# A change to a kernel

A Trainium2 kernel in raw Bass. Each change is traced through the code before it is run; then its result is given, and at the end why.

## The inputs

From the reference program:

~~~python
D_MODEL = 1024
BATCH = 1
SEQ = 1024
DEPTH = 1
DEC_BATCH = 8
DEC_SEQ = 8
PAST_LEN = 2048
PAGE_SIZE = 128
HEAD_DIM = 64
N_HEADS = 8
N_KV_HEADS = 2
ATTN_WIDTH = N_HEADS * HEAD_DIM
KV_WIDTH = N_KV_HEADS * HEAD_DIM
ROPE_DIM = HEAD_DIM // 4
ROPE_THETA = 500000.0
IDX_HEADS = 8
IDX_DIM = 64
TOPK_MAX = 256
QBLK = 128
POOL_WIDTH = D_MODEL - ATTN_WIDTH
POOL_WINDOWS = (2, 4, 8, 16)
POOL_GROUP = POOL_WIDTH // len(POOL_WINDOWS)
POOL_STATE = max(POOL_WINDOWS) - 1
MIX_WIDTH = POOL_WIDTH + ATTN_WIDTH
IN_SPLITS = (POOL_WIDTH, ATTN_WIDTH, KV_WIDTH, KV_WIDTH, IDX_HEADS * IDX_DIM, IDX_DIM, IDX_HEADS)
IN_WIDTH = POOL_WIDTH + ATTN_WIDTH + 2 * KV_WIDTH + IDX_HEADS * IDX_DIM + IDX_DIM + IDX_HEADS
N_GROUPS = 4
EXPERTS_PER_GROUP = 8
N_EXPERTS = N_GROUPS * EXPERTS_PER_GROUP
EXPERT_TOPK = 2
EXPERT_HIDDEN = 256
MOE_BLOCK = 128
NORM_EPS = 1e-6
kernel_name = 'hybrid_pool_dsa_hmoe_step'
_drawn_inputs = setup_inputs
def setup_inputs(seed: int = 0) -> dict:
    key = jax.random.key(seed)
    ks = jax.random.split(key, 24)
    n_pages = PAST_LEN // PAGE_SIZE
    n_pool = (DEC_BATCH * n_pages * 5) // 4
    f32 = jnp.float32
    nrm = lambda k, shape, s: jax.random.normal(k, shape, f32) * s
    page_table = jax.random.permutation(ks[6], n_pool)[:DEC_BATCH * n_pages].reshape(DEC_BATCH, n_pages).astype(jnp.int32)
    return {
        'x_prompt': nrm(ks[0], (BATCH, SEQ, D_MODEL), 1.0),
        'x_sample': nrm(ks[1], (DEC_BATCH, DEC_SEQ, D_MODEL), 1.0),
        'cache_k': nrm(ks[2], (DEPTH, n_pool, PAGE_SIZE, N_KV_HEADS, HEAD_DIM), 1.0),
        'cache_v': nrm(ks[3], (DEPTH, n_pool, PAGE_SIZE, N_KV_HEADS, HEAD_DIM), 1.0),
        'cache_idx_k': nrm(ks[4], (DEPTH, n_pool, PAGE_SIZE, IDX_DIM), 1.0),
        'state_pool': nrm(ks[5], (DEPTH, DEC_BATCH, POOL_STATE, POOL_WIDTH), 1.0),
        'page_table': page_table,
        'norm_mix_g': 1.0 + nrm(ks[7], (DEPTH, D_MODEL), 0.05),
        'w_in': nrm(ks[8], (DEPTH, D_MODEL, IN_WIDTH), D_MODEL ** -0.5),
        'pool_w': nrm(ks[9], (DEPTH, len(POOL_WINDOWS), POOL_GROUP, POOL_GROUP), POOL_GROUP ** -0.5),
        'pool_scale': 1.0 + nrm(ks[10], (DEPTH, POOL_WIDTH), 0.1),
        'w_out': nrm(ks[11], (DEPTH, MIX_WIDTH, D_MODEL), MIX_WIDTH ** -0.5),
        'norm_ffn_g': 1.0 + nrm(ks[12], (DEPTH, D_MODEL), 0.05),
        'router_group_w': nrm(ks[13], (DEPTH, D_MODEL, N_GROUPS), D_MODEL ** -0.5),
        'router_group_b': nrm(ks[14], (DEPTH, N_GROUPS), 0.01),
        'router_expert_w': nrm(ks[15], (DEPTH, D_MODEL, N_EXPERTS), D_MODEL ** -0.5),
        'router_expert_b': nrm(ks[16], (DEPTH, N_EXPERTS), 0.01),
        'expert_w_gate': nrm(ks[17], (DEPTH, N_EXPERTS, D_MODEL, EXPERT_HIDDEN), D_MODEL ** -0.5),
        'expert_w_up': nrm(ks[18], (DEPTH, N_EXPERTS, D_MODEL, EXPERT_HIDDEN), D_MODEL ** -0.5),
        'expert_w_down': nrm(ks[19], (DEPTH, N_EXPERTS, EXPERT_HIDDEN, D_MODEL), EXPERT_HIDDEN ** -0.5),
        'final_norm_g': 1.0 + nrm(ks[20], (D_MODEL,), 0.05),
    }
def setup_inputs(seed=0):
    import zlib
    import numpy as np
    out = dict(_drawn_inputs(seed))
    spreads = {}
    factors = {'router_group_b': 3.865, 'router_expert_b': 3.827}
    for name, (base, spread) in spreads.items():
        noise = np.random.default_rng([zlib.crc32(name.encode()), seed]).standard_normal(out[name].shape)
        drawn = base * np.exp(spread * noise) if base else spread * noise
        out[name] = __import__('jax').numpy.asarray(drawn.astype(out[name].dtype))
    for name, factor in factors.items():
        out[name] = (out[name] * factor).astype(out[name].dtype)
    return out
~~~

## The kernel

This version passes the check below. Parts that the changes do not touch are left out, as marked.

~~~python
from contextlib import ExitStack
import numpy as np
import concourse.bass as bass
from concourse import mybir
F32 = mybir.dt.float32
BF16 = mybir.dt.bfloat16
U32 = mybir.dt.uint32
I32 = mybir.dt.int32
ALU = mybir.AluOpType
ACT = mybir.ActivationFunctionType
AX = mybir.AxisListType
P = 128
D = 1024
KC = D // P
SEQ = 1024
NT = SEQ // P
SB, ST = 8, 8
SR = SB * ST
NTOK = SEQ + SR
TILES = NT + 1
PAST, PAGE = 2048, 128
NPG = PAST // PAGE
SLOTS = PAST // P
LS = PAST + ST
HD, NH, NKV = 64, 8, 2
GH = NH // NKV
ROPE = 16
TOPK = 256
NIN = 1864
CU, CQ, CK, CV, CQI, CKI, CWI = 0, 512, 1024, 1152, 1280, 1792, 1856
WINDOWS = (2, 4, 8, 16)
HALO = 15
# ... lines 33 to 39 stand in the diff
EPS = 1e-6
SCALE = HD ** -0.5
BIG = 1e30
ITERS = 26
EARLY = {7: 10, 8: 12}
ZS = 20
ORDER = [NT] + list(range(NT))
CC = {}
_at = 0
for _n, _w in (("ident", P), ("dmask", P), ("tri", P), ("ones", P), ("cos", TILES * ROPE), ("sin", TILES * ROPE),
               ("pinv", 4 * 16), ("iota", NE), ("tailmask", ST), ("diag", ST), ("tokid", TILES), ("pmod", 1), ("eps", 1), ("z", 1)):
    CC[_n] = (_at, _at + _w)
    _at += _w
NCONST = _at
def constants():
    c = np.zeros((P, NCONST), np.float32)
    def put(name, a):
        lo, hi = CC[name]
        a = np.asarray(a, np.float32)
        c[:a.shape[0], lo:hi] = a.reshape(a.shape[0], -1)
    r = np.arange(P)
    put("ident", np.eye(P))
    put("dmask", np.where(r[None, :] <= r[:, None], 0.0, -BIG))
    put("tri", (r[:, None] < r[None, :]))
    put("ones", np.ones((P, P)))
    half = ROPE // 2
    inv = np.power(np.float32(500000.0), -np.arange(half, dtype=np.float32) / np.float32(half)).astype(np.float32)
    pos = np.zeros((TILES, P), np.float32)
    pos[:NT] = np.arange(SEQ).reshape(NT, P)
    pos[NT, :SR] = PAST + np.arange(SR) % ST
    ang = (pos[:, :, None] * inv).astype(np.float32)
    co, si = np.cos(ang), np.sin(ang)
    put("cos", np.concatenate([co, co], -1).transpose(1, 0, 2))
    put("sin", np.concatenate([-si, si], -1).transpose(1, 0, 2))
    put("pinv", np.tile(np.stack([1.0 / np.minimum(np.arange(16) + 1, w) for w in WINDOWS]).reshape(1, -1), (P, 1)))
    put("iota", np.tile(np.arange(NE)[None], (P, 1)))
    rs = np.arange(SR)
    put("tailmask", np.where(np.arange(ST)[None] <= (rs % ST)[:, None], 0.0, -BIG))
    put("diag", ((rs % ST)[:, None] == np.arange(ST)[None]))
    tok = np.arange(TILES)[None] * P + r[:, None]
    put("tokid", np.minimum(tok, NTOK - 1))
    put("pmod", (r % (P // NPG))[:, None])
    put("eps", np.full((P, 1), EPS))
    s = np.zeros((SR, SB, NH, ST), np.float32)
    for b in range(SB):
        for t in range(ST):
            s[b * ST + t, b, :, t] = 1.0
    return c, s.reshape(SR, SB * SR)
def mask_at(i):
    return P * (i * (i + 1) // 2)
def program(nc, x_prompt, x_sample, cache_k, cache_v, cache_idx_k, state_pool, page_table, norm_mix_g, w_in,
            pool_w, pool_scale, w_out, norm_ffn_g, router_group_w, router_group_b, router_expert_w,
            router_expert_b, expert_w_gate, expert_w_up, expert_w_down, final_norm_g, const_table, head_select,
            y_prompt, y_sample, k_prompt, v_prompt, idx_k_prompt, pool_prompt,
            k_sample, v_sample, idx_k_sample, pool_sample):
    ctx = ExitStack()
    with ctx:
        def sem(name):
            return ctx.enter_context(nc.semaphore(name))
        TOTAL = 53200
        mem = ctx.enter_context(nc.sbuf_tensor("mem", [P, TOTAL], F32))
        ps = ctx.enter_context(nc.psum_tensor("ps", [P, 8, 512], F32))
        at = [0]
        def cut(n, shape=None, dt=F32):
            lo = at[0]
            at[0] += n
            assert at[0] <= TOTAL, at[0]
            v = mem[:, lo:lo + n]
            if dt is not F32:
                v = v.bitcast(dt)
            if shape:
                names = "abcd"[:len(shape)]
                v = v.rearrange(f"p ({' '.join(names)}) -> p {' '.join(names)}", **dict(zip(names, shape)))
            return v
        con = cut(NCONST)
        selb = cut(SB * SR // 2, (SB, SR), BF16)
        stat = cut(256)
        gb = cut(D)
        psc = cut(4)
        early = at[0]
        qT = cut(4 * NTOK, (4, NTOK))
        kiT = cut(NTOK)
        kT = cut(NTOK)
        V = cut(TILES * P, (TILES, P))
        mix_at = at[0]
        mixP = cut(4 * NTOK, (4, NTOK))
# ... lines 126 to 167 left out
        zslots = cut(NBLK * 16, None, I32)
# ... lines 169 to 172 left out
        x2 = cut(2 * D, (2, D))
        x2T = cut(D, (KC, P))
        Osb = cut(512)
        mixA = cut(512, (4, P))
        at[0] = region
        mixS = cut(4 * SR, (4, SR))
        Os = cut(P)
        KTs = cut(LS)
        Ps = cut(LS)
        PTs = cut((SLOTS + 1) * SR, (SLOTS + 1, SR))
        Kin = [SC[:, 0:2048].rearrange("p (s d) -> p s d", d=P), cut(2048, (SLOTS, P))]
        Vin = [SC[:, 2048:4096].rearrange("p (s d) -> p s d", d=P), cut(2048, (SLOTS, P))]
        Vnew = rl[:, :, :].rearrange("p a n -> p (a n)")[0:ST, :].rearrange("t (b n) -> t b n", b=SB)
        assert at[0] <= TOTAL
        at[0] = early
        wgu, wdn = [], []
        for start, end in ((early, mix_at), (mask_at_word, rl_end)):
            at[0] = start
            wgu.append(cut(2 * KC * HID, (2, KC, HID)))
            wdn.append(cut(2 * D, (2, D)))
            assert at[0] <= end
        at[0] = persistent + 1400
        xg = cut(2 * D, (2, D))
        xgT = cut(2 * KC * CAP, (2, KC, CAP))
        sg = cut(2 * 2 * CAP, (2, 2 * CAP))
        hT = cut(2 * 2 * CAP, (2, 2, CAP))
        assert at[0] <= TOTAL
        at[0] = mix_at
        ob = cut(2 * D, (2, D))
        assert at[0] <= mask_at_word
        at[0] = early
        o1 = cut(2 * D, (2, D))
        o2 = cut(2 * D, (2, D))
        hc = cut(2 * D, (2, D))
        yc = cut(2 * D, (2, D))
        sq = cut(D)
        def const(name, rows=P):
            lo, hi = CC[name]
            return con[0:rows, lo:hi]
        def ident(n):
            return con[0:n, CC["ident"][0]:CC["ident"][0] + n]
        def cs(name, i, rows):
            lo = CC[name][0] + i * ROPE
            return con[0:rows, lo:lo + ROPE]
        def rows(i):
            return SR if i == NT else P
        ssq, std, rstd = stat[:, 0:9], stat[:, 9:18], stat[:, 18:27]
        lo_, hi_, mid_, midh_ = (stat[:, 30 + 7 * j:37 + 7 * j] for j in range(4))
        cnt_, t1_, t2_, need_ = (stat[:, 219 + 7 * j:226 + 7 * j] for j in range(4))
        mx, nb = stat[:, 60:68], stat[:, 68:76]
        esum, einv = stat[:, 76:92], stat[:, 92:108]
        ssq2, std2, rstd2 = stat[:, 108:117], stat[:, 117:126], stat[:, 126:135]
        wsc = stat[0:SR, 135:143]
        pt_i = stat[:, 143:151].bitcast(I32)
        pidx = stat[:, 151:159].bitcast(U32)
        smx, snb, sesum, seinv = (stat[0:SR, 160 + 8 * j:168 + 8 * j] for j in range(4))
        ssq3, std3, rstd3 = stat[:, 192:201], stat[:, 201:210], stat[:, 210:219]
        rt_at = [0]
        def rcut(n, dt=F32):
            rt_at[0] += n
            v = rt[:, rt_at[0] - n:rt_at[0]]
            return v if dt is F32 else v.bitcast(dt)
        bias36 = rcut(36)
        L = rcut(36)
        G8 = rcut(8)
        gm8, gi8 = rcut(8), rcut(8, U32)
        E32 = rcut(NE)
        em8, ei8 = rcut(8), rcut(8, U32)
        r1 = rcut(8)
        gexp = rcut(4)
        oh4 = rcut(4)
        OH = rcut(2 * NE).rearrange("p (k e) -> p k e", k=2)
        A = rcut(NE)
        ASUM = rcut(NE)
        rkt = rcut(NE)
        RK = rcut(2 * TILES).rearrange("p (i k) -> p i k", k=2)
        EF = rcut(2 * TILES).rearrange("p (i k) -> p i k", k=2)
        CW = rcut(2 * TILES).rearrange("p (i k) -> p i k", k=2)
        dest = rcut(2 * TILES, U32).rearrange("p (i k) -> p i k", k=2)
        cntE, ovE, ovS, ovX, ovT = (rcut(NE) for _ in range(5))
# ... lines 253 to 258 stand in the diff
        slot_tok = rcut(NBLK, U32)
        assert rt_at[0] <= 1400
        def scv(i):
            lo = mask_at(i) - mask_at(2)
            return SC[:, lo:lo + P * (i + 1)]
        def maskv(i):
            return mask[:, mask_at(i):mask_at(i) + P * (i + 1)]
        def bank(b, r=P, n=512):
            return ps[0:r, b, 0:n]
        def rowsof(ap, i):
            return ap[0][i * P:(i + 1) * P] if i < NT else ap[1]
        x_rows = (x_prompt[0], x_sample.rearrange("b t d -> (b t) d"))
        k_rows = (k_prompt[0, 0].rearrange("t g d -> t (g d)"), k_sample[0].rearrange("b t g d -> (b t) (g d)"))
        v_rows = (v_prompt[0, 0].rearrange("t g d -> t (g d)"), v_sample[0].rearrange("b t g d -> (b t) (g d)"))
        ik_rows = (idx_k_prompt[0, 0], idx_k_sample[0].rearrange("b t d -> (b t) d"))
        y_rows = (y_prompt[0], y_sample.rearrange("b t d -> (b t) d"))
# ... lines 275 to 281 stand in the diff
        up_k = expert_w_up[0].rearrange("e (p c) n -> e p c n", c=KC)
        down_k = expert_w_down[0].rearrange("e (c p) n -> e p c n", c=2)
        SPP = PAGE // SLOTS
        ci_rows = cache_idx_k[0].rearrange("n (c s) d -> (n c) (s d)", c=SPP)
        ck_rows = cache_k[0].rearrange("n (c s) g d -> (n c) (s g d)", c=SPP)
        cv_rows = cache_v[0].rearrange("n (c s) g d -> (n c) (s g d)", c=SPP)
        PART = {"T0": 0, "T1": 1, "U": 2, "Q": 3, "QI": 4, "KV": 5, "S0": 6, "S1": 7}
        order = [("T0", "state"), ("T0", ("x", 0)), ("T1", ("x", 0))]
        score_steps = {}
        m = 0
        for n in range(TILES + 1):
            if n < TILES:
                order += [(q, n) for q in ("U", "Q", "KV", "QI")]
            if n + 1 < TILES:
                order += [("T0", ("x", n + 1)), ("T1", ("x", n + 1))]
            if n:
                order += [("T0", ("q", n - 1)), ("T1", ("qi", n - 1)), ("T0", ("k", n - 1)), ("T1", ("pool", n - 1))]
                if n - 1 in (0, TILES - 1):
                    order += [("T0", ("u", n - 1))]
                i = ORDER[n - 1]
                score_steps[n - 1] = []
                if 2 <= i < NT:
                    for lo in range(0, P * (i + 1), 512):
                        for h in range(NH):
                            score_steps[n - 1].append((m, lo, min(512, P * (i + 1) - lo), h))
                            order += [(f"S{m % 2}", ("s", m))]
                            m += 1
        n_scores = m
        P2A = {"ACC": 0, "TR": 5, "PS0": 6, "PS1": 7}
        orderA = [("TR", (0, 0)), ("TR", (0, 1))]
        for b in range(SB):
            orderA += [(f"PS{(5 * b + q) % 2}", (b, q)) for q in range(5)]
            if b + 1 < SB:
                orderA += [("TR", (b + 1, 0)), ("TR", (b + 1, 1))]
        orderA += [("ACC", 0)]
        P2B = {"A0": 0, "A1": 2, "PT0": 4, "PT1": 5, "O": 6, "M": 7}
        def tail_tasks(i):
            return ([("OT", i)] if i < NT else []) + [("OP", i, 0), ("OP", i, 1), ("XR", i, 0), ("XR", i, 1), ("LG", i), ("RK", i)]
        def step(kind, idx):
            return [(kind,) + divmod(idx, NH)] if idx < NT * NH else []
        tasks = step("S", 0) + step("S", 1) + step("S", 2) + step("T", 0)
        for i in range(NT):
            rest = tail_tasks(i - 1) if i else []
            for h in range(NH):
                tasks += step("S", i * NH + h + 3)
                if h >= 1 and rest:
                    tasks.append(rest.pop(0))
                tasks += step("T", i * NH + h + 1) + [("V", i, h)]
            assert not rest
        tasks += tail_tasks(NT - 1)
        orderB = []
        npt = 0
        pt_use = {}
        for t in tasks + tail_tasks(NT):
            if t[0] == "S":
                orderB.append((f"A{t[2] % 2}", t))
            elif t[0] == "T":
                for c in range(0, t[1] + 1, 4):
                    pt_use[t + (c,)] = npt % 2
                    orderB.append((f"PT{npt % 2}", t + (c,)))
                    npt += 1
            elif t[0] == "V":
                if t[2] == 0:
                    orderB.append(("O", ("V", t[1])))
            else:
                orderB.append(("M", t))
        orderB.append(("M", "count"))
        P2C = {"SS": 0, "TK0": 5, "TK1": 6, "PV": 7}
        orderC = []
        ntk = 0
        tk_use = {}
        def tk(key):
            nonlocal ntk
            tk_use[key] = ntk % 2
            orderC.append((f"TK{ntk % 2}", key))
            ntk += 1
        def tks(kind, b):
            for c in range({"k": 4, "p": 3, "o": 1}[kind]):
                tk((kind, b, c))
        tks("k", 0)
# ... lines 362 to 420 left out
        toki_ready, slots_cleared, dest_ready, slots_out, slots_in = (
            sem("toki_ready"), sem("slots_cleared"), sem("dest_ready"), sem("slots_out"), sem("slots_in"))
# ... lines 423 to 553 left out
        def _(pool):
            steps = [0]
            def link(ins):
                steps[0] += 1
                ins.then_inc(pool_step, 1)
                pool.wait_ge(pool_step, steps[0])
# ... lines 560 to 567 left out
            pool.tensor_copy(mask[:, 0:P], const("dmask")).then_inc(init_done, 1)
            pool.tensor_copy(mask[:, 2 * P:3 * P], const("dmask")).then_inc(init_done, 1)
# ... lines 570 to 573 left out
            def rope(n):
# ... lines 575 to 584 left out
                link(pool.tensor_tensor(z[:, :, 0:ROPE], rt1[0:r], rt2[0:r], ALU.add))
# ... lines 586 to 592 left out
            def pooling(n):
# ... lines 594 to 610 left out
                link(pool.tensor_tensor(cutv(sa, g4, 1, T), cutv(u, g4, 1, T), cutv(u, g4, 0, T - 1), ALU.add))
                g3 = slice(1, 4)
                link(pool.tensor_tensor(cutv(sb_, g3, 3, T), cutv(sa, g3, 3, T), cutv(sa, g3, 1, T - 2), ALU.add))
                g2 = slice(2, 4)
                link(pool.tensor_tensor(cutv(sa, g2, 7, T), cutv(sb_, g2, 7, T), cutv(sb_, g2, 3, T - 4), ALU.add))
                link(pool.tensor_tensor(cutv(sb_, 3, 15, T), cutv(sa, 3, 15, T), cutv(sa, 3, 7, T - 8), ALU.add))
# ... lines 617 to 636 left out
            for n in range(TILES):
# ... lines 638 to 641 left out
                if n == 0:
                    pool.wait_ge(pt_in, 16 * SPP)
                    pool.tensor_scalar(pidx, pt_i, float(SPP), const("pmod")[:, 0:1], ALU.mult, ALU.add).then_inc(pidx_ready, 1)
# ... lines 645 to 649 left out
            for b in range(SB):
                link(pool.tensor_scalar(WS[0:SR, b, b * ST:(b + 1) * ST], const("diag", SR), wsc[:, b:b + 1], None, ALU.mult))
            for g in range(NKV):
                q0 = qT[HD * g:HD * (g + 1), :, SEQ:NTOK].rearrange("p h (b t) -> p b h t", b=SB)
# ... lines 654 to 659 left out
            zero = zslots[:, 0:NBLK * CAP // P * 16]
            link(pool.memset(zslots, 0))
            pool.dma_start(slot_dram[0:NBLK * CAP].rearrange("(p c) k -> p (c k)", p=P), zero).then_inc(slots_cleared, 16)
            per = OVB * CAP * D // (P * 512)
            pool.dma_start(eo_dram[NE * CAP:NBLK * CAP, :].rearrange("(p c) n -> p (c n)", p=P).rearrange("p (c n) -> p c n", c=per),
# ... lines 665 to 673 left out
            def scatter(i):
                r = rows(i)
                pool.wait_ge(first_ready, i + 1)
                for k in range(2):
                    pool.indirect_dma_start(slot_dram, bass.IndirectOffsetOnAxis(ap=first[0:r, i, k:k + 1], axis=0),
# ... lines 679 to 696 left out
            pool.dma_start(slot_tok[0:CAP, 0:NE].bitcast(I32), slot_dram[0:NE * CAP, 0:1].rearrange("(c p) k -> p (c k)", p=CAP),
# ... lines 698 to 711 left out
            with pool.If(some > 0):
                for i in range(TILES):
                    r = rows(i)
                    for k in range(2):
                        pool.indirect_dma_start(slot_dram, bass.IndirectOffsetOnAxis(ap=dest[0:r, i, k:k + 1], axis=0),
                                                toki[0:r, i, :], None).then_inc(ov_slots, 16)
                pool.wait_ge(ov_slots, 16 * 2 * TILES)
                pool.dma_start(slot_tok[0:CAP, NE:NBLK].bitcast(I32),
                               slot_dram[NE * CAP:NBLK * CAP, 0:1].rearrange("(c p) k -> p (c k)", p=CAP),
# ... lines 721 to 740 left out
        def _(pe):
# ... lines 742 to 914 left out
            def tail(t):
                kind, i = t[0], t[1]
# ... lines 917 to 919 left out
                if kind == "OT":
# ... lines 921 to 923 left out
                elif kind == "OP":
# ... lines 925 to 935 left out
                elif kind == "XR":
# ... lines 937 to 940 left out
                elif kind == "LG":
# ... lines 942 to 946 left out
                elif kind == "RK":
                    pe.wait_ge(A_ready, i + 1)
                    mm(ps[0:r, 7, 0:NE], const("tri")[0:r, 0:r], A[0:r, :], start=True, stop=False)
                    ins = mm(ps[0:r, 7, 0:NE], const("ones")[:, 0:r], ASUM[:, :], start=False, stop=True)
# ... lines 951 to 1033 left out
            mm(ps[:, 7, 0:NE], const("ones"), ASUM[:, :], start=True, stop=True).then_inc(filled["2bM"], 1)
# ... lines 1035 to 1111 left out
        def _(act):
# ... lines 1113 to 1117 left out
            def root(n):
                r = rows(ORDER[n])
                act.wait_ge(ssq_ready, n + 1)
                fn(std[0:r, n:n + 1], ssq[0:r, n:n + 1], ACT.Sqrt, scale=1.0 / D, bias=const("eps", r)).then_inc(std_ready, 1)
# ... lines 1122 to 1245 left out
            def tail(t):
                kind, i = t[0], t[1]
                r, s = rows(i), i % 2
                if kind == "OT":
                    take(act, "2b", "M", t)
                    copy(mixA[:, :, :], four(ps[:, 7, :], P)).then_inc(emptied["2bM"], 1)
                elif kind == "OP" and t[2] == 1:
# ... lines 1253 to 1258 left out
                    fn(std2[0:r, i:i + 1], ssq2[0:r, i:i + 1], ACT.Sqrt, scale=1.0 / D, bias=const("eps", r)).then_inc(std2_ready, 1)
                elif kind == "XR":
                    take(act, "2b", "M", t)
                    copy(x2T[:, 4 * t[2]:4 * t[2] + 4, 0:r], four(ps[:, 7, :], r)).then_inc(emptied["2bM"], 1)
                elif kind == "LG":
# ... lines 1264 to 1266 left out
            for t in tasks:
                kind, i = t[0], t[1]
                if kind == "S":
# ... lines 1270 to 1274 left out
                elif kind == "T":
# ... lines 1276 to 1283 left out
                elif kind != "V":
# ... lines 1285 to 1385 left out
            for i in range(TILES):
# ... lines 1387 to 1392 left out
                fn(std3[0:r, i:i + 1], ssq3[0:r, i:i + 1], ACT.Sqrt, scale=1.0 / D, bias=const("eps", r)).then_inc(std3_ready, 1)
        @block.vector
        def _(dve):
            v = nc.vector
            steps = [0]
            def link(ins):
                steps[0] += 1
                ins.then_inc(dve_step, 1)
                dve.wait_ge(dve_step, steps[0])
            def inv_rms(n):
# ... lines 1403 to 1405 left out
                v.tensor_tensor_reduce(out=junk[0:r, 0:D], in0=x, in1=x, scale=1.0, scalar=0.0, op0=ALU.mult, op1=ALU.add,
# ... lines 1407 to 1409 left out
            def add_scores(n):
                i = ORDER[n]
                sc = scv(i)
                for m, lo, w, h in score_steps[n]:
# ... lines 1414 to 1417 left out
                    else:
                        dve.wait_ge(score_added, m)
                        v.scalar_tensor_tensor(out=dst, in0=src, scalar=wt, in1=dst, op0=ALU.mult, op1=ALU.add).then_inc(score_added, 1)
                dve.wait_ge(score_added, score_steps[n][-1][0] + 1)
            def bound(group, c0):
                R, cols = group[0][2], slice(c0, c0 + len(group))
                lo, hi, mid, midh = (x[0:R, cols] for x in (lo_, hi_, mid_, midh_))
                for a, (sc, w, _, lastmask, _, _) in enumerate(group):
# ... lines 1426 to 1428 left out
                    ins = v.tensor_tensor(sc[:, w - k:w], sc[:, w - k:w], lastmask, ALU.add)
# ... lines 1430 to 1432 left out
                link(v.tensor_tensor(mid, lo, hi, ALU.add))
                link(v.tensor_scalar(midh, mid, 0.5, None, ALU.mult))
            def halve(group, c0, base):
# ... lines 1436 to 1440 left out
                    k[0] += 1
                    ins.then_inc(dve_step, 1)
                    dve.wait_ge(dve_step, base + k[0])
                for a, (sc, w, _, _, _, bufs) in enumerate(group):
                    if a >= 3:
                        dve.wait_ge(dve_step, base + (a - 2))
                    v.tensor_scalar(bufs[a % 3][0:R, 0:w], sc, mid[:, a:a + 1], None, ALU.is_ge, ALU.add,
                                    accum_out=cnt[:, a:a + 1]).then_inc(dve_step, 1)
                k[0] = n
                dve.wait_ge(dve_step, base + n)
                v.tensor_scalar(t1, cnt, float(TOPK), -2 * BIG, ALU.is_lt, ALU.mult)
                lnk(v.tensor_scalar(t2, cnt, float(TOPK), 2 * BIG, ALU.is_ge, ALU.mult))
                v.tensor_tensor(t1, t1, midh, ALU.add)
                lnk(v.tensor_tensor(t2, t2, midh, ALU.add))
                v.tensor_tensor(lo, lo, t1, ALU.max)
                lnk(v.tensor_tensor(hi, hi, t2, ALU.min))
                lnk(v.tensor_tensor(mid, lo, hi, ALU.add))
                v.tensor_scalar(midh, mid, 0.5, None, ALU.mult)
                return k[0]
            def unhalve(group, c0):
                R, cols = group[0][2], slice(c0, c0 + len(group))
                v.tensor_scalar(lo_[0:R, cols], lo_[0:R, cols], 2.0, None, ALU.mult)
                link(v.tensor_scalar(hi_[0:R, cols], hi_[0:R, cols], 2.0, None, ALU.mult))
            def admit(entry, c):
                sc, w, R, _, out, (_, G, T) = entry
                g, t, nd = G[0:R, 0:w], T[0:R, 0:w], need_[0:R, c:c + 1]
                link(v.tensor_scalar(g, sc, hi_[0:R, c:c + 1], None, ALU.is_gt, ALU.add, accum_out=nd))
                v.tensor_scalar(nd, nd, -1.0, float(TOPK), ALU.mult, ALU.add)
                link(v.scalar_tensor_tensor(out=t, in0=sc, scalar=lo_[0:R, c:c + 1], in1=g, op0=ALU.is_ge, op1=ALU.subtract))
                yield
                link(v.tensor_tensor_scan(sc, t, t, 0.0, ALU.add, ALU.max))
                yield
                link(v.scalar_tensor_tensor(out=t, in0=sc, scalar=nd, in1=t, op0=ALU.is_le, op1=ALU.mult))
                yield
                link(v.scalar_tensor_tensor(out=t, in0=t, scalar=-1.0, in1=g, op0=ALU.add, op1=ALU.add))
                yield
                link(v.tensor_scalar(out, t, BIG, None, ALU.mult))
            def prompt_group(tiles):
                return [(scv(i), P * (i + 1), P, const("dmask"), maskv(i), (junk, selG, selT)) for i in tiles]
            def halvings(group, c0, times):
                base, per = steps[0], len(group) + 4
                with dve.Fori(0, times // 2) as it:
                    halve(group, c0, it * (2 * per) + base)
                    assert halve(group, c0, it * (2 * per) + (base + per)) == per
                steps[0] += per * times
            def admit_group(group, c0):
                unhalve(group, c0)
                for a, entry in enumerate(group):
                    for _ in admit(entry, c0 + a):
                        pass
            def select_samples():
                group = [(SCs[0:SR, :], LS, SR, const("tailmask", SR), smask[0:SR, :], (sJ, sG, sT))]
                bound(group, 6)
                yield
                for _ in range(ITERS):
                    steps[0] += halve(group, 6, steps[0])
                    yield
                unhalve(group, 6)
                yield from admit(group[0], 6)
                dve.nop().then_inc(smask_ready, 1)
            inv_rms(0)
            inv_rms(1)
            near, far = prompt_group((2, 3, 4)), prompt_group((5, 6, 7))
            for n in range(TILES + 1):
                if n + 2 < TILES:
                    inv_rms(n + 2)
                if n == TILES - 2:
                    bound(near, 0)
                if n in EARLY:
                    halvings(near, 0, EARLY[n])
                if n and score_steps[n - 1]:
                    add_scores(n - 1)
            dve.drain().then_inc(phase1, 1)
            halvings(near, 0, ITERS - sum(EARLY.values()))
            bound(far, 3)
            halvings(far, 3, ITERS)
            take(dve, "2a", "TR", (SB - 1, 1))
            admit_group(near, 0)
            admit_group(far, 3)
            dve.nop().then_inc(masks_ready, 1)
# ... lines 1521 to 1526 stand in the diff
            link(v.memset(EF[:, :, :], 0.0))
            dve.wait_ge(init_done, 6)
            def route(i):
                r = rows(i)
                v.tensor_tensor(L[0:r, :], ps[0:r, 7, 0:36], bias36[0:r, :], ALU.add).then_inc(emptied["2bM"], 1)
                copied(dve, "2b", "M", ("LG", i))
                link(v.tensor_copy(G8[0:r, 0:NG], L[0:r, 0:NG]))
                link(v.max(gm8[0:r, :], G8[0:r, :]))
                link(v.max_index(gi8[0:r, :], gm8[0:r, :], G8[0:r, :]))
                link(v.tensor_copy(r1[0:r, 4:5], gi8[0:r, 0:1]))
                link(v.tensor_scalar(oh4[0:r, :], const("iota", r)[:, 0:NG], r1[0:r, 4:5], None, ALU.is_equal))
                link(v.tensor_scalar(oh4[0:r, :], oh4[0:r, :], -1.0, BIG, ALU.add, ALU.mult))
                pen = oh4[0:r, :].unsqueeze(2).broadcast_to([r, NG, EPG])
                link(v.tensor_tensor(E32[0:r, :].rearrange("p (g e) -> p g e", g=NG), L[0:r, NG:36].rearrange("p (g e) -> p g e", g=NG),
                                     pen, ALU.add))
                link(v.max(em8[0:r, :], E32[0:r, :]))
                link(v.max_index(ei8[0:r, :], em8[0:r, :], E32[0:r, :]))
                link(v.tensor_scalar(r1[0:r, 0:1], gm8[0:r, 0:1], -1.0, None, ALU.mult))
                v.tensor_tensor(r1[0:r, 1:2], em8[0:r, 1:2], em8[0:r, 0:1], ALU.subtract).then_inc(logits_split, 1)
                link(v.tensor_copy(EF[0:r, i, :], ei8[0:r, 0:2]))
                for k in range(2):
                    link(v.tensor_scalar(OH[0:r, k, :], const("iota", r), EF[0:r, i, k:k + 1], None, ALU.is_equal))
                v.tensor_tensor(A[0:r, :], OH[0:r, 0, :], OH[0:r, 1, :], ALU.add).then_inc(A_ready, 1)
                dve.wait_ge(gexp_ready, i + 1)
                link(v.tensor_scalar(r1[0:r, 5:6], r1[0:r, 3:4], 1.0, None, ALU.add))
                link(v.tensor_tensor(r1[0:r, 5:6], r1[0:r, 5:6], r1[0:r, 2:3], ALU.mult))
                link(v.reciprocal(CW[0:r, i, 0:1], r1[0:r, 5:6]))
                link(v.tensor_tensor(CW[0:r, i, 1:2], CW[0:r, i, 0:1], r1[0:r, 3:4], ALU.mult))
            def rank(i):
                r = rows(i)
                for k in range(2):
                    ins = v.tensor_tensor_reduce(out=rkt[0:r, :], in0=ps[0:r, 7, 0:NE], in1=OH[0:r, k, :], scale=1.0, scalar=0.0,
                                                 op0=ALU.mult, op1=ALU.add, accum_out=RK[0:r, i, k:k + 1])
                    if k == 0:
                        link(ins)
                ins.then_inc(emptied["2bM"], 1)
# ... lines 1563 to 1573 stand in the diff
                r, s = rows(i), i % 2
                if kind == "OP":
                    take(dve, "2b", "M", t)
                    dve.wait_ge(xr_in[s], 16 * (i // 2 + 1))
                    half = hb[0:r, s, 512 * t[2]:512 * t[2] + 512]
                    v.tensor_tensor(half, ps[0:r, 7, :], half, ALU.add).then_inc(emptied["2bM"], 1)
                    if t[2] == 1:
                        dve.wait_ge(std2_ready, i + 1)
                        if i == 0:
                            dve.wait_ge(gb_in, 16)
                        link(v.reciprocal(rstd2[0:r, i:i + 1], std2[0:r, i:i + 1]))
                        v.scalar_tensor_tensor(out=x2[0:r, s, :], in0=hb[0:r, s, :], scalar=rstd2[0:r, i:i + 1], in1=gb[0:r, :],
                                               op0=ALU.mult, op1=ALU.mult).then_inc(x2_ready, 1)
                elif kind == "LG":
                    take(dve, "2b", "M", t)
                    if i == 0:
                        dve.wait_ge(rw_in, 64)
                    route(i)
                elif kind == "RK":
                    take(dve, "2b", "M", t)
                    rank(i)
            def last_chunk(i, h):
                return ("T", i, h, 4 if i >= 4 else 0)
            samples = select_samples()
            for t in tasks:
                kind, i = t[0], t[1]
                if kind == "V" and i >= 2:
                    next(samples, None)
                if kind == "S":
                    h, w, idx = t[2], P * (i + 1), i * NH + t[2]
                    take(dve, "2b", f"A{h % 2}", t)
                    if idx >= 3:
                        key = last_chunk(*divmod(idx - 3, NH))
                        take(dve, "2b", f"PT{pt_use[key]}", key)
                    sc2 = ps[:, 2 * (h % 2):2 * (h % 2) + 2, :].rearrange("p b n -> p (b n)")[:, 0:w]
                    v.tensor_tensor_reduce(out=Sm[:, idx % 3, 0:w], in0=sc2, in1=maskv(i), scale=1.0, scalar=-3e38, op0=ALU.add,
                                           op1=ALU.max, accum_out=mx[:, h:h + 1]).then_inc(emptied[f"2bA{h % 2}"], 1)
                    copied(dve, "2b", f"A{h % 2}", t)
                    v.tensor_scalar(nb[:, h:h + 1], mx[:, h:h + 1], -SCALE, None, ALU.mult).then_inc(s_masked, 1)
                elif kind == "T":
                    h = t[2]
                    if i >= 4:
                        part = pt_use[t + (4,)]
                        n = i + 1 - 4
                        take(dve, "2b", f"PT{part}", t + (4,))
                        if i * NH + h >= 2:
                            dve.wait_ge(av_done, i * NH + h - 1)
                        v.tensor_copy(PT[:, h % 2, 4:4 + n, :], ps[:, 4 + part, 0:n * P].rearrange("p (j q) -> p j q", q=P))\
                            .then_inc(emptied[f"2bPT{part}"], 1)
                elif kind == "V":
                    if t[2] == NH - 1:
                        take(dve, "2b", "O", ("V", i))
                        if i:
                            take(dve, "2b", "M", ("OT", i - 1))
                        dve.wait_ge(s_exp, (i + 1) * NH)
                        e8 = slice(8 * (i % 2), 8 * (i % 2) + 8)
                        link(v.reciprocal(einv[:, e8], esum[:, e8]))
                        inv = einv[:, e8].rearrange("p (g b) -> p g b", g=NKV).unsqueeze(3).broadcast_to([P, NKV, GH, HD])
                        v.tensor_tensor(Osb[:, :].rearrange("p (b g d) -> p g b d", g=NKV, b=GH),
                                        ps[:, 6, :].rearrange("p (g b d) -> p g b d", g=NKV, b=GH), inv, ALU.mult)\
                            .then_inc(emptied["2bO"], 1)
                else:
                    tail(t)
            assert next(samples, "through") == "through"
            dve.drain().then_inc(prompts_done, 1)
            dve.wait_ge(prompts_done, 3)
            flat = ps[:, :, :].rearrange("p b n -> p (b n)")
            def keep_keys(b):
                for c in (0, 1):
                    part = tk_use["k", b, c]
                    take(dve, "2c", f"TK{part}", ("k", b, c))
                    v.tensor_copy(KTs[:, 512 * c:512 * (c + 1)], ps[:, 5 + part, :]).then_inc(emptied[f"2cTK{part}"], 1)
            keep_keys(0)
            for b in range(SB):
                take(dve, "2c", "SS", b)
                link(v.tensor_reduce(smx[:, b:b + 1], flat[0:SR, 0:LS], AX.X, ALU.max))
                v.tensor_scalar(snb[:, b:b + 1], smx[:, b:b + 1], -SCALE, None, ALU.mult).then_inc(smax_ready, 1)
                if b + 1 < SB:
                    keep_keys(b + 1)
                copied(dve, "2c", "SS", b)
# ... lines 1654 to 1659 left out
            link(v.tensor_scalar(ovT[:, :], const("iota"), float(CAP), float(CAP), ALU.mult, ALU.add))
            many = NTOK // CAP
# ... lines 1662 to 1664 left out
            link(v.tensor_reduce(ovE[:, :], wide, AX.X, ALU.add))
            link(v.memset(ovT[:, :], 0.0))
            link(v.tensor_tensor_scan(ovX[:, :], ovE[:, :], ovT[:, :], 0.0, ALU.add, ALU.add))
            link(v.tensor_tensor(ovS[:, :], ovX[:, :], ovE[:, :], ALU.subtract))
            efl, rkf = EF[:, :, :].rearrange("p i k -> p (i k)"), RK[:, :, :].rearrange("p i k -> p (i k)")
            n = 2 * TILES
            wide = sJ.bitcast(F32)[:, 0:n * NE].rearrange("p (a e) -> p a e", e=NE)
            link(v.tensor_tensor(wide, const("iota").unsqueeze(1).broadcast_to([P, n, NE]),
                                 efl.unsqueeze(2).broadcast_to([P, n, NE]), ALU.is_equal))
            link(v.tensor_tensor(wide, wide, ovS[:, :].unsqueeze(1).broadcast_to([P, n, NE]), ALU.mult))
            link(v.tensor_reduce(OS[:, :], wide, AX.X, ALU.add))
            link(v.scalar_tensor_tensor(out=DF[:, :], in0=OS[:, :], scalar=1.0, in1=efl, op0=ALU.mult, op1=ALU.subtract))
            link(v.tensor_scalar(DF[:, :], DF[:, :], float(CAP), float((NE - 1) * CAP), ALU.mult, ALU.add))
            link(v.tensor_scalar(DB[:, :], rkf, float(CAP), None, ALU.is_ge))
            link(v.tensor_tensor(DF[:, :], DF[:, :], DB[:, :], ALU.mult))
            link(v.tensor_tensor(DF[:, :], DF[:, :], rkf, ALU.add))
            link(v.scalar_tensor_tensor(out=DF[:, :], in0=efl, scalar=float(CAP), in1=DF[:, :], op0=ALU.mult, op1=ALU.add))
            link(v.tensor_copy(dest[:, :, :].rearrange("p i k -> p (i k)"), DF[:, :]))
            wide = sJ.bitcast(F32)[:, 0:OVB * NE].rearrange("p (j e) -> p j e", e=NE)
            link(v.tensor_tensor(wide, ovX[:, :].unsqueeze(1).broadcast_to([P, OVB, NE]),
                                 const("iota")[:, 0:OVB].unsqueeze(2).broadcast_to([P, OVB, NE]), ALU.is_le))
            link(v.tensor_reduce(ovf[:, 0:OVB], wide, AX.X, ALU.add))
            link(v.tensor_copy(ovf[:, OVB:OVB + 1], ovX[:, NE - 1:NE]))
            link(v.tensor_scalar(ovf[:, 0:OVB], ovf[:, 0:OVB], float(NE - 1), None, ALU.min))
# ... lines 1689 to 1744 left out
            for i in range(TILES):
# ... lines 1746 to 1750 left out
                v.scalar_tensor_tensor(out=yc[0:r, s, :], in0=o1[0:r, s, :], scalar=CW[0:r, i, 0:1], in1=hc[0:r, s, :],
                                       op0=ALU.mult, op1=ALU.add).then_inc(ysum_ready, 1)
                dve.wait_ge(ysum_ready, 2 * i + 1)
                v.scalar_tensor_tensor(out=yc[0:r, s, :], in0=o2[0:r, s, :], scalar=CW[0:r, i, 1:2], in1=yc[0:r, s, :],
                                       op0=ALU.mult, op1=ALU.add).then_inc(ysum_ready, 1)
# ... lines 1756 to 1763 left out
def kernel(**inputs):
# ... lines 1765 to 1770 left out
    for name, a in values:
        arrays[f"in_{name}"] = a
        args.append(nc.dram_tensor(f"in_{name}", a.shape, mybir.dt.from_np(a.dtype), kind="ExternalInput").ap())
    for i, shape in enumerate(_OUTS):
        args.append(nc.dram_tensor(f"out_{i}", shape, F32, kind="ExternalOutput").ap())
# ... lines 1776 to 1778 left out
~~~

## The check

Each version is built for the chip and then run in the instruction-level simulator with its race detector on. The run must end, and the outputs must be finite and agree with the reference within bounds. A version can fail by a data race, a semaphore race, a deadlock, NaN or inf, wrong values, a read of memory that it has not written, or a refusal by the build. The simulator fills memory that was never written with NaN and refuses most reads of bytes that still belong to an earlier tile.

## Change 1, to the kernel above

~~~diff
--- before.py
+++ after.py
@@ -33,7 +33,7 @@
 NG, EPG = 4, 8
 NE = NG * EPG
 HID = 256
-CAP = 96
+CAP = 72
 OVB = 2 * NTOK // CAP
 OVB += -OVB % 8
 NBLK = NE + OVB
@@ -253,6 +253,7 @@
         OS, DB, DF = (rcut(2 * TILES) for _ in range(3))
         first = rcut(2 * TILES, U32).rearrange("p (i k) -> p i k", k=2)
         FF = rcut(2)
+        behind = rcut(1)
         toki = rcut(16 * TILES, I32).rearrange("p (i k) -> p i k", k=16)
         ovb = rcut(OVB + 1, I32)
         ovf = rcut(OVB + 1)
@@ -275,7 +276,7 @@
         h_dram = nc.dram_tensor("h_rows", (NTOK, D), F32, kind="Internal").ap()
         xn_dram = nc.dram_tensor("xn_rows", (NTOK, D), F32, kind="Internal").ap()
         w_dram = nc.dram_tensor("index_weights", (SR, NH), F32, kind="Internal").ap()
-        slot_dram = nc.dram_tensor("slot_tokens", (NBLK * CAP + 1, 16), I32, kind="Internal").ap()
+        slot_dram = nc.dram_tensor("slot_tokens", (NBLK * CAP + P, 16), I32, kind="Internal").ap()
         eo_dram = nc.dram_tensor("expert_rows", (NBLK * CAP, D), F32, kind="Internal").ap()
         w_in_k = w_in[0].rearrange("(p c) n -> p c n", c=KC)
         gate_k = expert_w_gate[0].rearrange("e (p c) n -> e p c n", c=KC)
@@ -1521,6 +1522,7 @@
             dve.wait_ge(phase1, 4)
             dve.wait_ge(phase2a, 3)
             link(v.memset(ASUM[:, :], 0.0))
+            link(v.tensor_scalar(behind, const("tokid")[:, 0:1], float(NBLK * CAP), None, ALU.add))
             link(v.memset(G8[:, NG:8], -BIG))
             link(v.memset(A[:, :], 0.0))
             link(v.memset(RK[:, :, :], 0.0))
@@ -1563,11 +1565,11 @@
                 copied(dve, "2b", "M", ("RK", i))
                 v.tensor_tensor(ASUM[0:r, :], ASUM[0:r, :], A[0:r, :], ALU.add).then_inc(ASUM_ready, 1)
                 dve.wait_ge(ASUM_ready, i + 1)
-                link(v.tensor_scalar(FF[0:r, :], RK[0:r, i, :], float(CAP), float(NBLK * CAP), ALU.is_ge, ALU.mult))
+                link(v.tensor_scalar(FF[0:r, :], RK[0:r, i, :], float(CAP), float(NBLK * CAP + P), ALU.is_ge, ALU.mult))
                 link(v.tensor_tensor(FF[0:r, :], FF[0:r, :], RK[0:r, i, :], ALU.add))
                 link(v.scalar_tensor_tensor(out=FF[0:r, :], in0=EF[0:r, i, :], scalar=float(CAP), in1=FF[0:r, :],
                                             op0=ALU.mult, op1=ALU.add))
-                link(v.tensor_scalar(FF[0:r, :], FF[0:r, :], float(NBLK * CAP), None, ALU.min))
+                link(v.tensor_scalar(FF[0:r, :], FF[0:r, :], behind[0:r, :], None, ALU.min))
                 v.tensor_copy(first[0:r, i, :], FF[0:r, :]).then_inc(first_ready, 1)
             def tail(t):
                 kind, i = t[0], t[1]
~~~

### Trace

1. The hunks, in order.
 - `CAP` goes from 96 to 72. This resizes `OVB`, `NBLK`, the slot and expert DRAM rows, and `xgT`, `sg`, `hT`, `zslots`, `slot_tok`.
 - A new one-word `behind` is cut from `rt`.
 - `slot_dram` gets P dump rows instead of 1.
 - One new vector op writes `behind` from `tokid`.
 - `rank` uses `NBLK * CAP + P` as the overflow addend and clamps to `behind` instead of a constant.

2. Derived numbers. `2 * NTOK // CAP` is 2176 // 72 = 30, and `OVB += -OVB % 8` gives 32. `NBLK` is 64 and `NBLK*CAP` is 4608 (5376 before). Zero fill: 4608/128 = 36 rows per partition, so 576 words of the 1024 in `zslots`. The `eo_dram` tail is 2304 rows, 18 per partition; `per` = 32*72*1024/65536 = 36 chunks of 512, equal to 18*1024. All divide.

3. Does `OVB` = 32 overrun a table? `const("iota")[:, 0:OVB]` takes 32 of `NE` = 32 columns, an exact fit. The `OVB * NE` view of `sJ` needs 1024 words, where 768 were needed. The cut of `sJ` is left out, so its end is not decidable here. `many` is 15, and (1088-72)/72 rounds up to 15, so the worst expert is covered.

4. Space in `rt`: through `FF` 626 words, `behind` 627, `toki` 771, `ovb` and `ovf` 837, `slot_tok` 901 from the printed cuts. `assert rt_at[0] <= 1400` leaves wide room. `zslots` grows by 128 words in a region whose other cuts are left out; the total cannot be formed.

5. Is `behind` written before use and legal? `link(v.tensor_scalar(behind, const("tokid")[:, 0:1], ...))` waits on its own `dve_step` before any `rank`. Column 0 of `tokid` is p, so `behind` is 4608+p, exact in fp32. `behind[0:r, :]` is a [r,1] fp32 pointer scalar starting at partition 0, a form VectorE takes. The tile with r = 64 reads 64 written rows.

6. Index arithmetic. Expert 31, rank 71: 31*72+71 = 2303, below 4608, kept by `ALU.min`. Rank 72, expert 0: 4736+72 = 4808, clamped to 4608+p. The largest dump row is 4735, and the tensor has 4736 rows. No access is out of bounds, and the old clash with `NBLK*CAP` alone is gone. The dump rows are not zeroed, and the printed reads of `slot_dram` stop at `NBLK*CAP`.

7. How often is a dump row used? 2176 assignments over 32 experts average 68. At 96 an expert needed about three standard deviations (roughly 8 to 9) to overflow, so the dump row was probably idle. At 72 several experts must be expected to overflow, by tens of assignments, and ranks reach 72 mostly in tiles 6 to 8. The `pool.If(some > 0)` branch will then run too.

8. Are the dump writes unique? Inside one DMA, yes: partition p alone names 4608+p. The Trainium skill's DMA page demands unique indices within one DMA, and the new row per partition satisfies that. Across DMAs, no: `behind` depends on p, not on i or k. `scatter(i)` loops `for k in range(2)`; if token p of tile 7 overflows with both choices, k=0 and k=1 both write row 4608+p. Tile 8's token p can hit it again.

9. Does anything order those writes? The print shows `pool.wait_ge(first_ready, i + 1)` once per tile, ahead of the k loop, and that semaphore counts VectorE copies. No wait on a scatter's completion appears before the k loop, nor at the top of its body. The DMA page states that two DMAs through one engine or queue are unordered without a completion wait. The tail of `scatter` (line 679 on) is left out, so a wait there cannot be excluded. With some 60 overflowing assignments spread over about six scatters and 128 rows, repeated p is very likely.

10. Does the value matter? Nothing printed reads the dump rows, so the result is unaffected; the conflict is one of ordering only. The overflow scatter in `pool.If` uses `dest`, unique per assignment, and ends with `wait_ge(ov_slots, 16 * 2 * TILES)`, a full count of 288. Its order against the earlier load of `slot_tok` lies in lines left out.

11. Weighing. Shapes, bounds and the new operand hold. The likely first fault is two scatter DMAs writing the same dump row unordered, once overflow becomes common. The main doubts are a hidden wait and whether such indirect writes are compared row by row.

Verdict before the run: it fails with a data race (chance of passing: 48 in 100).

### Result

The version failed with a data race.

~~~text
RaceCondition: Single-core race (core 0)
WRITE(slot_tokens) without proper synchronization with prior op WRITE(slot_tokens) that updates slots_out to 240, but this WRITE only waited on slots_out >= 0. Both are SDMA packets (numbered per (queue, engine) ring, over the whole run, in the order their producers registered them): prior is packet #53 on SWDGE queue 0 (qPoolDynamic) engine 14; current is packet #54 on SWDGE queue 0 (qPoolDynamic) engine 14: same ring (engine 14), but no packet from #53 up to (not including) #54 carries DMB or WB, and a bit on the later packet itself orders nothing before it. Remedy: DMB or WB on the earlier  [cut]
Prior Instruction I-749 :  PL DMACopy out=[dt.int32@slot_tokens_set:[[16, 4736], [1, 16]]] in=[dt.int32@mem_set+25931:[[53200, 128], [1, 16]], dt.uint32@mem_set+25812:[[53200, 128], [1, 1]], R[Pool_last_index_747]] queue=qPoolDynamic mode=Copy oob_is_err=True cce_op=AluOpType.bypass single_packet=False ant_dge_precooked=False  update:S[slots_out]+=16
Current Instruction I-752 :  PL DMACopy out=[dt.int32@slot_tokens_set:[[16, 4736], [1, 16]]] in=[dt.int32@mem_set+25931:[[53200, 128], [1, 16]], dt.uint32@mem_set+25813:[[53200, 128], [1, 1]], R[Pool_last_index_750]] queue=qPoolDynamic mode=Copy oob_is_err=True cce_op=AluOpType.bypass single_packet=False ant_dge_precooked=False  update:S[slots_out]+=16
~~~

## Trying a fix

Steps 8 and 9 found this. `slots_out` at 240 is the fifteenth scatter: tile 7. The index words 25812 and 25813 are its k=0 and k=1, with one `toki` source at 25931. Each token and choice needs its own dump row. The remedy is cut in the message.

~~~diff
--- before.py
+++ after.py
@@ -254,5 +254,5 @@
         first = rcut(2 * TILES, U32).rearrange("p (i k) -> p i k", k=2)
         FF = rcut(2)
-        behind = rcut(1)
+        behind = rcut(2 * TILES).rearrange("p (i k) -> p i k", k=2)
         toki = rcut(16 * TILES, I32).rearrange("p (i k) -> p i k", k=16)
         ovb = rcut(OVB + 1, I32)
@@ -277,5 +277,5 @@
         xn_dram = nc.dram_tensor("xn_rows", (NTOK, D), F32, kind="Internal").ap()
         w_dram = nc.dram_tensor("index_weights", (SR, NH), F32, kind="Internal").ap()
-        slot_dram = nc.dram_tensor("slot_tokens", (NBLK * CAP + P, 16), I32, kind="Internal").ap()
+        slot_dram = nc.dram_tensor("slot_tokens", (NBLK * CAP + 2 * NTOK, 16), I32, kind="Internal").ap()
         eo_dram = nc.dram_tensor("expert_rows", (NBLK * CAP, D), F32, kind="Internal").ap()
         w_in_k = w_in[0].rearrange("(p c) n -> p c n", c=KC)
@@ -1523,5 +1523,6 @@
             dve.wait_ge(phase2a, 3)
             link(v.memset(ASUM[:, :], 0.0))
-            link(v.tensor_scalar(behind, const("tokid")[:, 0:1], float(NBLK * CAP), None, ALU.add))
+            for k in range(2):
+                link(v.tensor_scalar(behind[:, :, k:k + 1], const("tokid").unsqueeze(2), float(NBLK * CAP + k * NTOK), None, ALU.add))
             link(v.memset(G8[:, NG:8], -BIG))
             link(v.memset(A[:, :], 0.0))
@@ -1566,9 +1567,9 @@
                 v.tensor_tensor(ASUM[0:r, :], ASUM[0:r, :], A[0:r, :], ALU.add).then_inc(ASUM_ready, 1)
                 dve.wait_ge(ASUM_ready, i + 1)
-                link(v.tensor_scalar(FF[0:r, :], RK[0:r, i, :], float(CAP), float(NBLK * CAP + P), ALU.is_ge, ALU.mult))
+                link(v.tensor_scalar(FF[0:r, :], RK[0:r, i, :], float(CAP), float(NBLK * CAP + 2 * NTOK), ALU.is_ge, ALU.mult))
                 link(v.tensor_tensor(FF[0:r, :], FF[0:r, :], RK[0:r, i, :], ALU.add))
                 link(v.scalar_tensor_tensor(out=FF[0:r, :], in0=EF[0:r, i, :], scalar=float(CAP), in1=FF[0:r, :],
                                             op0=ALU.mult, op1=ALU.add))
-                link(v.tensor_scalar(FF[0:r, :], FF[0:r, :], behind[0:r, :], None, ALU.min))
+                link(v.tensor_tensor(FF[0:r, :], FF[0:r, :], behind[0:r, i, :], ALU.min))
                 v.tensor_copy(first[0:r, i, :], FF[0:r, :]).then_inc(first_ready, 1)
             def tail(t):
~~~

Dump row 4608 + k*1088 + token is distinct for every used tile, partition and choice; the largest is 6783 of 6784 rows. The addend 6784 keeps every overflow above its clamp, and real slots stay below 4608. `rt` grows by 17 words to about 918 of 1400. The main risk is the overflow branch, likely idle before: its scatter rewrites ordinary rows too, and its order against the first load of `slot_tok` rests on left-out lines. Passing remains more likely than not. Chance of passing: 66 in 100.

The patched version passed the check.

The pass confirms that distinct dump rows remove the conflict; the version was not run on a chip. The patch cures the fault without an added wait on the scatters and gives up no part of the change, at the price of 2048 more rows in `slot_dram`. "Each token and choice needs its own dump row" is too strong: a completion wait between the scatters would also order them. The forecast's doubt about the overflow branch rested on left-out lines.

## Why change 1 failed

The rule that decides the case stands on the Trainium skill's DMA page: the writes of two DMAs through one engine or queue are not ordered unless the issuing engine waits for the earlier DMA's completion before it issues the later one. Uniqueness inside one DMA does not replace that wait.

The passing kernel clamps every overflow to the single row `NBLK*CAP`; its protection was probably that no two choices reached rank 96 (not run).

On a chip the printed loads of `slot_dram` stop at `NBLK*CAP`, so the disputed row feeds nothing: only the checker objects (not run).

The trace in hindsight. The verdict was right. Steps 8 and 9 decided it and hold: step 8 saw that `behind` depends on neither i nor k and gave tile 7 with k=0 and k=1 as its example, the very pair reported.

Step 7's overflow counts and step 9's "very likely" were estimates. Step 9's open doubt about a hidden wait is settled by "only waited on slots_out >= 0". Step 11's doubt is very likely settled too: earlier scatters use the same tensor and pass unreported, and the report comes first at tile 7, so rows seem to be compared. The clash of tile 7 with tile 8 in step 8 was not run by itself; the patched version has distinct rows there also.

To carry over. When a smaller capacity sends more scatter entries to dump rows, check that the dump row is unique across every scatter DMA in flight (tile and choice), not only across the partitions of one DMA, unless a completion wait separates them.
